# A change to a kernel

A Trainium2 kernel in raw Bass. Each change is traced through the code before it is run; then its result is given, and at the end why.

## The inputs

From the reference program:

~~~python
D_MODEL = 1024
BATCH = 1
SEQ = 128
DEPTH = 2
DEC_BATCH = 1
DEC_SEQ = 512
PAST_LEN = 128
GRID_W = 64
N_MIXERS = 2
N_MLA_LAYERS = (DEPTH + 1) // 2
N_NAT_LAYERS = DEPTH // 2
MLA_HEADS = 16
MLA_NOPE_DIM = 64
MLA_ROPE_DIM = 32
MLA_V_DIM = 64
MLA_Q_LORA = 384
MLA_KV_LORA = 256
MLA_IN_DIM = MLA_Q_LORA + MLA_KV_LORA + MLA_ROPE_DIM
MLA_SCALE = (MLA_NOPE_DIM + MLA_ROPE_DIM) ** -0.5
ROPE_THETA = 10000.0
NAT_HEADS = 16
NAT_HEAD_DIM = D_MODEL // NAT_HEADS
NAT_SCALE = NAT_HEAD_DIM ** -0.5
WIN_H = 8
WIN_W = 16
Q_COLS = WIN_W
K_COLS = 2 * WIN_W
N_COL_BLOCKS = GRID_W // Q_COLS
N_EXPERTS = 16
N_GROUPS = 4
EXPERTS_PER_GROUP = N_EXPERTS // N_GROUPS
TOPK_GROUPS = 1
TOP_K = 2
D_EXPERT = 256
Q_BLOCK = 128
NORM_EPS = 1e-6
NEG_INF = -1e30
kernel_name = 'hybrid_mla_natten_grouped_moe_diffusion_step'
~~~

The reference program's inputs, by name, type and shape:

~~~text
x_prompt: float32 [1, 128, 1024]
x_sample: float32 [1, 512, 1024]
cache_mla_ckv: float32 [1, 1, 128, 256]
cache_mla_krope: float32 [1, 1, 128, 32]
cache_nat_k: float32 [1, 1, 128, 16, 64]
cache_nat_v: float32 [1, 1, 128, 16, 64]
c: float32 [1, 1024]
c_ctx: float32 [1024]
w_ada: float32 [2, 1024, 6144]
b_ada: float32 [2, 6144]
norm_mix: float32 [2, 1024]
norm_ffn: float32 [2, 1024]
norm_final: float32 [1024]
mla_w_in: float32 [1, 1024, 672]
mla_q_norm: float32 [1, 384]
mla_w_uq: float32 [1, 384, 1536]
mla_kv_norm: float32 [1, 256]
mla_w_ukv: float32 [1, 256, 2048]
mla_w_o: float32 [1, 1024, 1024]
nat_w_qkv: float32 [1, 1024, 3072]
nat_rpb: float32 [1, 16, 15, 31]
nat_w_o: float32 [1, 1024, 1024]
w_router: float32 [1024, 16]
router_bias: float32 [16]
moe_w_gate: float32 [2, 16, 1024, 256]
moe_w_up: float32 [2, 16, 1024, 256]
moe_w_down: float32 [2, 16, 256, 1024]
~~~

## The kernel

This version passes the check below. Parts that the changes do not touch are left out, as marked.

~~~python
from contextlib import ExitStack
import numpy as np
import concourse.bass as bass
from concourse import mybir
F32 = mybir.dt.float32
I32 = mybir.dt.int32
U32 = mybir.dt.uint32
ALU = mybir.AluOpType
ACT = mybir.ActivationFunctionType
AXX = mybir.AxisListType.X
P = 128
D = 1024
KD = D // P
NT = 5
# ... lines 15 to 17 left out
GRID_W, ROWS = 64, 8
# ... lines 19 to 21 left out
QL, KVL = 384, 256
# ... lines 23 to 28 left out
LOCAL = 256
# ... lines 30 to 33 left out
TLEN = TOEP * 8
# ... lines 35 to 40 left out
C_ID, C_TRI, C_ONE = 0, 128, 256
# ... lines 42 to 52 left out
NCONST = 1083
K_IOTA, K_LT, K_STEP, K_BASE, K_FIRST = 0, 128, 384, 388, 404
NK = 420
def constants():
    c = np.zeros((P, NCONST + NK), np.float32)
    p = np.arange(P)
    c[:, C_ID:C_ID + P] = np.eye(P)
# ... lines 60 to 65 left out
        at = C_MASK + n * LOCAL
# ... lines 67 to 89 left out
def build(nc, a, o):
    with ExitStack() as ctx:
        def sem(name):
            return ctx.enter_context(nc.semaphore(name))
        def sb(name, n, parts=P, dt=F32):
            return ctx.enter_context(nc.sbuf_tensor(name, [parts, n], dt))
        const = sb("const", NCONST)
        X = sb("resid", NT * D)
        W = sb("weights", 3 * 4096)
        HT = sb("ht", KD * TOK)
        R = sb("rows", 6 * D)
# ... lines 101 to 107 left out
        st = sb("stats", 160)
# ... lines 109 to 113 left out
        PS = ctx.enter_context(nc.psum_tensor("PS", [P, 8 * 512], F32))
        mod = modT[:, :].rearrange("p (x c k) -> p x c k", x=2, c=2)
        ident = const[:, C_ID:C_ID + P]
        ones = const[:, C_ONE:C_ONE + 1].to_broadcast([P, P])
        tri = const[:, C_TRI:C_TRI + P]
        def x_(t):
            return X[:, t * D:(t + 1) * D]
        def row(i):
            return R[:, i * D:(i + 1) * D]
        def w_place(slot, n):
# ... lines 124 to 129 stand in the diff
            return v if k is None else v.rearrange("p (k n) -> p k n", k=k)
        def bank(b, n=512, at=0):
            return PS[:, b * 512 + at:b * 512 + at + n]
        hT = HT[:, :].rearrange("p (k t) -> p k t", k=KD)
        OT = hT
        HB = [big(7296 + i * D, D) for i in range(NT)]
# ... lines 136 to 143 left out
        cqT = R[:, 0:1920].rearrange("p (k t) -> p k t", k=3)
        ckvT = R[:, 1920:3456].rearrange("p (k t) -> p k t", k=2)
        Pm = [[R[:, 3456 + (2 * i + j) * 640:3456 + (2 * i + j + 1) * 640] for j in range(2)] for i in range(2)]
        PTm = [R[:, 0:1280], rt[:, 0:1280]]
        ckc = R[:, 5376:5632]
# ... lines 149 to 157 left out
        biasb = [R[:, i * 1152:(i + 1) * 1152].rearrange("p (v k) -> p v k", v=3) for i in range(4)]
        Pn = [[W[:, 4096 + (2 * i + j) * 384:4096 + (2 * i + j + 1) * 384] for j in range(2)] for i in range(3)]
        PTn = [[W[:, 6400 + (2 * i + j) * 384:6400 + (2 * i + j + 1) * 384] for j in range(2)] for i in range(2)]
# ... lines 161 to 188 left out
        GU = [big(2304, 4096), big(15616, 4096), W[:, 0:4096], W[:, 4096:8192], HT[:, 0:4096]]
        DN = [W[:, 8192:10240], W[:, 10240:12288], R[:, 0:2048], R[:, 2048:4096]]
        gfin = HT[:, 4096:4096 + D]
        modD = nc.dram_tensor("modrows", [DEPTH, 2, 6 * D], F32).ap()
        toepD = nc.dram_tensor("toeplitz", [H, 2 * ROWS, TLEN], F32).ap()
        hD, xD = ([nc.dram_tensor(f"{n}rows{l}", [TOK + P, D], F32).ap() for l in range(DEPTH)] for n in "hx")
# ... lines 195 to 217 left out
        m_mm, m_b, m_cp, m_st, m_tr, m_md = (sem(f"ada_{n}") for n in ("products", "bias_in", "rows", "stored", "transposed", "columns"))
# ... lines 219 to 227 left out
            "k_rope_ready", "q_rope_ready", "krope_copied"))
        a_s, a_mx, a_ex, a_ri, a_pt, a_pa, a_pd, a_pv, a_oc, a_o = (sem(f"att_{n}") for n in (
            "scores", "max", "exp", "rinv", "pT", "pT_act", "pT_dve", "pv", "oT_raw", "oT"))
        k_mm, k_ea, k_ed, q_mm, q_ea = (sem(n) for n in ("kT_done", "kT_act", "kT_dve", "qT_done", "qT_act"))
        ORDER = (CTX, 0, 1, 2, 3)
        NW = H // 2 * NT
# ... lines 234 to 240 stand in the diff
        kc_in, kc_tr, kc_ta, kc_td = sem("natcache_in"), sem("kc_ko_transposed"), sem("kcT_kout_act"), sem("kcT_kout_dve")
        ko_out = sem("kout_stored")
        vs_in = sem("v_shifted")
        rr_lt, rr_lc, rr_lg, rr_sg, rr_m, rr_cnt, rr_tot, rr_tab, rr_hot, rr_info = (sem(n) for n in (
            "logitsT_parts", "logitsT_copied", "logits", "scores", "choice", "ranks", "choices_summed", "tile_table", "first_slots", "first_info"))
        u_in = [sem(f"expert_gateup_in{i}") for i in range(5)]
# ... lines 247 to 259 left out
        LOADS = [[("ada", 0, j) for j in FRONT] + [("win", 0, 0), ("win", 0, 1), ("uq", 0, 0), ("uq", 0, 1), ("ukv", 0, 0)]
# ... lines 261 to 282 left out
            return every[:at].count(every[at])
        def w_slot(what, l=0, j=0):
            g = 0 if (what, l, j) in LOADS[0] else 1
            n = LOADS[g].index((what, l, j))
            return SLOTS_[g][n], w_rank(g, n)
        def w_wait(eng, what, l=0, j=0):
# ... lines 289 to 294 stand in the diff
            sp.dma_start(vecs[0:16, :], a["cond"]).then_inc(s_vec, 16)
            sp.dma_start(const[:, :], a["const"][:, 0:NCONST]).then_inc(s_const, 16)
            def static_load(g, n):
                if w_rank(g, n):
                    sp.wait_ge(w_used[SLOTS_[g][n]], w_rank(g, n))
                src = source(*LOADS[g][n])
                slot = SLOTS_[g][n]
                if slot == 3:
                    half = src.shape[1] // 2
                    sp.dma_start(R[:, 0:half], src[:, 0:half]).then_inc(w_in[slot], 16)
                    sp.dma_start(R[:, half:2 * half], src[:, half:]).then_inc(w_half, 16)
                else:
                    sp.dma_start(w_place(slot, src.shape[1]), src).then_inc(w_in[slot], 16)
# ... lines 308 to 319 left out
            def bias_in_head(h):
                for v in range(3):
                    off = (h * 2 + (v == 1)) * ROWS * TLEN + (TOEP - 32 - TSTART[v]) * ROWS
                    src = bass.AP(toepD.tensor, off, [[ROWS, 16], [TLEN, ROWS], [1, LOCAL]])
                    sp.dma_start(biasb[h % 4][:, v, P:], src).then_inc(b_in[h % 4], 16)
# ... lines 325 to 397 left out
        def _(pool):
# ... lines 399 to 403 left out
            def spread(dst, l, cond, m, sm):
                pool.dma_start(dst, bass.AP(modD.tensor, ((l * 2 + cond) * 48 + m) * P, [[0, P], [1, D]])).then_inc(sm, 16)
# ... lines 406 to 431 left out
            for v, (d0, d1) in enumerate(((0, 31), (7, 23))):
                for r in range(ROWS):
                    ins = pool.tensor_scalar(toep[:, v, r, TOEP - 16 - d1:TOEP - 16 - d0, :], rpbr[:, 31 - d1:31 - d0, 7 - r:15 - r], -1.0, None, ALU.mult)
# ... lines 435 to 450 left out
            def rotate(src, dst, t, nh):
                cs, sn = (const[:, c + 16 * t:c + 16 * t + 16].rearrange("p (x i) -> p x i", x=2).unsqueeze(1).to_broadcast([P, nh, 2, 8])
                          for c in (C_COS, C_SIN))
                tm = [ropet[:, n, 0:nh] for n in range(4)]
                x1, x2 = src[:, :, :, 0, :], src[:, :, :, 1, :]
                link(pool.tensor_tensor(tm[0], x1, cs, ALU.mult))
                link(pool.tensor_tensor(tm[1], x2, sn, ALU.mult))
                link(pool.tensor_tensor(tm[2], x1, sn, ALU.mult))
                link(pool.tensor_tensor(tm[3], x2, cs, ALU.mult))
                link(pool.tensor_tensor(dst[:, :, :, 0, :], tm[0], tm[1], ALU.subtract))
                return pool.tensor_tensor(dst[:, :, :, 1, :], tm[2], tm[3], ALU.add)
# ... lines 462 to 478 left out
            def attention_1():
# ... lines 480 to 484 left out
                def bias_masks(h):
                    pool.wait_ge(b_in[h % 4], 48 * (h // 4 + 1) + 16)
                    for n, v in enumerate((0, 2)):
                        mask = const[:, C_MASK + n * LOCAL:C_MASK + (n + 1) * LOCAL]
# ... lines 489 to 496 left out
                for j in range(2):
                    pool.wait_ge(g_ea, AT_EA["vproj"] + 5)
                    pool.wait_ge(g_ed, AT_ED["vproj"] + 5)
                    cols = slice(j * 512, (j + 1) * 512)
                    for i in range(3):
                        pool.dma_start(nvs[0:64, i, cols], nv[64:128, i, cols]).then_inc(vs_in, 16)
                        pool.dma_start(nvs[64:128, i, cols], nv[0:64, i + 1, cols]).then_inc(vs_in, 16)
# ... lines 504 to 507 left out
            for l in range(DEPTH):
# ... lines 509 to 515 left out
                pool.dma_start(rk, a["const"][:, NCONST:]).then_inc(r_ab, 16)
# ... lines 517 to 571 left out
                pool.nop().then_inc(e_gate, 1)
                add_rows(last_token(2), 0)
        @block.tensor
        def _(pe):
            def release(what, l=0, j=0):
                if w_used[w_slot(what, l, j)[0]] is not None:
# ... lines 578 to 583 stand in the diff
                    pe.wait_ge(m_cp, i if 4 <= i <= 16 else i - 1)
                if 13 <= i < 16:
                    pe.wait_ge(m_md, col_rank(i))
                slot = w_wait(pe, "ada", l, j)
                w = w_(slot, KD, 512)
                for k in range(KD):
                    if slot == 3 and k == KD // 2:
                        pe.wait_ge(w_half, 16)
                    for g in range(4):
                        ins = pe.matmul(PS[32 * g:32 * g + 2, ada_out_at(i):ada_out_at(i) + P], condT[:, 2 * k:2 * k + 2],
# ... lines 594 to 597 left out
            def mod_transpose(i):
# ... lines 599 to 601 left out
                transpose(PS[:, mod_at(i):mod_at(i) + P], modrow[:, :]).then_inc(m_tr, 1)
# ... lines 603 to 617 left out
            def logit_parts(l, t):
# ... lines 619 to 625 left out
                for k in range(2):
                    for g in range(4):
                        n = 2 * g + k
                        ins = pe.matmul(PS[32 * g:32 * g + E, at:at + P], wrt[:, n * E:(n + 1) * E], hT[:, n, t * P:(t + 1) * P],
                                        start=(k == 0), stop=(k == 1))
                ins.then_inc(rr_lt, 1)
            def logits(l, t):
# ... lines 633 to 635 left out
                pe.matmul(bank(6, E, t * E), lgT[t % 2], const[:, C_SEL:C_SEL + E], start=True, stop=True).then_inc(rr_lg, 1)
# ... lines 637 to 649 left out
            def zeroed(l):
                for b in range(2):
                    pe.wait_ge(g_ed, AT_ED[f"wo{l}"] + 2 * NT - 1 + b)
                    pe.matmul(bank(4 + b), ones, const[:, C_TRI:C_TRI + 1].to_broadcast([P, 512]), start=True, stop=False)
# ... lines 654 to 682 left out
            def lat_transposes(n):
# ... lines 684 to 695 left out
                for c in range(2):
                    src = lat[:, t, QL + c * P:QL + (c + 1) * P] if t is not None else ckc[:, c * P:(c + 1) * P]
                    ins = transpose(bank(b + 1, P, c * P), src)
# ... lines 699 to 701 left out
            pe.transpose(bank(5, 16), vecs[0:16, :], const[0:16, C_ID:C_ID + 16]).then_inc(s_vt, 1)
# ... lines 703 to 707 left out
            pe.transpose(bank(5, 48, 16), vecb[0:48, :], const[0:48, C_ID:C_ID + 48]).then_inc(s_vt, 1)
# ... lines 709 to 729 left out
            for j in range(2):
                w = w_(w_wait(pe, "uq", 0, j), 3, 768)
                for n in range(2):
                    for t in range(NT):
# ... lines 734 to 745 left out
                        if u == 13:
# ... lines 747 to 749 left out
                            for kt in range(6):
                                ins = transpose(PS[0:ROPE, kt * P:(kt + 1) * P], krw[:, kt, :])
# ... lines 752 to 755 left out
            def k_heads(p, b0=4):
                for n0, n1, b in ((0, 512, b0), (512, 768, b0 + 1)):
                    for k in range(2):
                        for par in range(2):
                            ins = pe.matmul(PS[64 * par:64 * par + 64, b * 512:b * 512 + n1 - n0], wkv[:, k, 2 * p + par, 0:NOPE],
# ... lines 761 to 771 left out
            def q_head(h, b=4):
                for t in range(NT):
                    ins = transpose(PS[0:QD, b * 512 + t * P:b * 512 + (t + 1) * P], q[:, t, h * QD:(h + 1) * QD])
# ... lines 775 to 782 left out
            def mla_scores(w):
# ... lines 784 to 789 left out
                for par in range(2):
                    h = 2 * p + par
                    if w >= 1:
                        pe.wait_ge(a_ex, 2 * (w - 1) + par + 1)
                    if par and i == (1 if p else 0):
                        pe.wait_ge(m_cp, 5 + p)
# ... lines 796 to 801 stand in the diff
                    ins.then_inc(a_s, 1)
            def mla_pT(w):
                if w >= 1:
                    pe.wait_ge(a_pa, w)
                    pe.wait_ge(a_pd, w)
                blocks = NT if w % NT else 1
# ... lines 808 to 815 stand in the diff
                t = ORDER[i]
# ... lines 817 to 838 stand in the diff
                    nxt = p + 1 < H // 2
                    if w >= 2:
                        pe.wait_ge(a_pa, w - 1)
                        pe.wait_ge(a_pd, w - 1)
                    else:
                        pe.wait_ge(q_ea, 2)
                    if i == 0 and nxt:
                        q_head(2 * p + 2)
                    if i == (1 if p else 0):
                        if w:
                            pe.wait_ge(a_ex, 2 * w)
# ... lines 850 to 854 left out
                    mla_scores(w)
                    if i == 0 and nxt:
                        pe.wait_ge(q_ea, 2 * p + 3)
                    if i == 2 and nxt:
                        pe.wait_ge(k_ea, p + 2)
# ... lines 860 to 872 stand in the diff
                s = f"f{l}"
                w = [w_(w_wait(pe, name, 0, j), KD, 512) for j in range(2)]
                pe.wait_ge(a_o, NW * (l + 1))
                for t in range(NT):
                    for j in range(2):
# ... lines 878 to 880 left out
                        for k in range(KD):
# ... lines 882 to 887 left out
                            ins = pe.matmul(bank(4 + j), OT[:, k, t * P:(t + 1) * P], w[j][:, k, :], start=(k == 0), stop=(k == KD - 1))
# ... lines 889 to 1023 left out
            def nat_scores(w):
                p, i = divmod(w, NT)
                t = ORDER[i]
                if w >= 2:
                    pe.wait_ge(a_mx, 2 * NW + 2 * w - 2)
                    if (w - 2) % NT == 0:
                        pe.wait_ge(a_ex, 2 * NW + 2 * w - 2)
                at = 2 * (w % 2)
                half = [slice(64 * par, 64 * par + 64) for par in range(2)]
# ... lines 1033 to 1041 left out
                        ins = pe.matmul(bank(at + par, P), lhs, kT[half[par], p, 512:640], start=True, stop=True)
                    ins.then_inc(a_s, 1)
            def nat_pT(w):
                if w >= 1:
                    pe.wait_ge(a_pa, NW + w)
                    pe.wait_ge(a_pd, NW + w)
# ... lines 1048 to 1069 stand in the diff
            pe.wait_ge(qk_ea, 8)
            pe.wait_ge(qk_ed, 8)
            pe.wait_ge(kc_ta, 2)
            pe.wait_ge(kc_td, 2)
            pe.wait_ge(g_ea, AT_EA["vproj"] + 5)
            pe.wait_ge(g_ed, AT_ED["vproj"] + 5)
            for w in range(NW + 3):
                if w < NW:
                    nat_scores(w)
                if w == 3:
                    pe.wait_ge(vs_in, 192)
# ... lines 1081 to 1086 stand in the diff
        @block.scalar
        def _(act):
            chain = [0]
            def link(ins):
                chain[0] += 1
                ins.then_inc(s_act, 1)
                act.wait_ge(s_act, chain[0])
            def rms(s, t):
                i = NORMS.index(s)
                ss, sd = (st[:, n + 5 * i:n + 5 * i + 5] for n in (0, 25))
                link(act.activation((HM if s == "m1" else HB)[t], x_(t), ACT.Square, accum_out=ss[:, t:t + 1]))
                act.activation(sd[:, t:t + 1], ss[:, t:t + 1], ACT.Sqrt, scale=1.0 / D, bias=const[:, C_EPS:C_EPS + 1]).then_inc(n_sd, 1)
            def warm(func):
                act.activation(st[:, 140:141], const[:, C_EPS:C_EPS + 1], func)
            def f_stage(l):
# ... lines 1102 to 1105 left out
                def columns(t):
                    act.wait_ge(n_tr, upto(s, t + 1))
                    act.activation(hT[:, 0:4, t * P:(t + 1) * P], bank(0).rearrange("p (c n) -> p c n", c=4), ACT.Copy).then_inc(n_ta, 1)
# ... lines 1109 to 1111 left out
                def parts(t):
                    act.wait_ge(rr_lt, NT * l + t + 1)
                    act.activation(lgT[t % 2], bank(3, P, t % 2 * P), ACT.Copy).then_inc(rr_lc, 1)
                def columns_2(t):
                    act.activation(hT[:, 4:8, t * P:(t + 1) * P], bank(1).rearrange("p (c n) -> p c n", c=4), ACT.Copy).then_inc(n_td, 1)
# ... lines 1117 to 1152 left out
            act.activation(st[:, 144:160], vecT[:, 0:16], ACT.Sigmoid).then_inc(s_sg, 1)
            act.wait_ge(s_const, 16)
            for t in range(NT + 1):
# ... lines 1156 to 1158 left out
                if t >= 1:
                    v = t - 1
                    act.wait_ge(n_tr, v + 1)
                    act.activation(hT[:, 0:4, v * P:(v + 1) * P], bank(2 * (v % 2)).rearrange("p (c n) -> p c n", c=4), ACT.Copy).then_inc(n_ta, 1)
# ... lines 1163 to 1172 left out
            junk = R[:, 5632:5632 + QL]
            def k_half(p, b=4):
                act.wait_ge(k_mm, p + 1)
                act.activation(kTh[2 * p % 4][0:NOPE, :], PS[0:NOPE, b * 512:b * 512 + 768], ACT.Copy).then_inc(k_ea, 1)
            def q_out(h, b=4):
                act.wait_ge(q_mm, h + 1)
                act.activation(qTh[h % 4][0:QD, :], PS[0:QD, b * 512:b * 512 + 640], ACT.Copy).then_inc(q_ea, 1)
            def lat_out(u):
                act.wait_ge(g_mm, AT_MM["win"] + u + 1)
                t, j = WIN[u]
                act.activation(lat[:, t, j * 336:(j + 1) * 336], bank(4, 336), ACT.Copy).then_inc(g_ea, 1)
            def lat_rms(t):
# ... lines 1185 to 1187 left out
                link(act.activation(junk, lat[:, t, 0:QL], ACT.Square, scale=QL ** -0.5, accum_out=st[:, at:at + 1]))
                link(act.activation(junk[:, 0:KVL], lat[:, t, QL:QL + KVL], ACT.Square, scale=KVL ** -0.5, accum_out=st[:, at + 1:at + 2]))
                act.activation(st[:, at + 10:at + 12], st[:, at:at + 2], ACT.Sqrt, bias=const[:, C_EPS:C_EPS + 1]).then_inc(l_sd, 1)
            def cq_out(t):
                n = t if t < CTX else 5
                act.wait_ge(l_tr, n + 1)
                act.activation(cqT[:, :, t * P:(t + 1) * P], bank(2 * (n % 2), QL).rearrange("p (c n) -> p c n", c=3), ACT.Copy).then_inc(l_ta, 1)
            def q_store(u):
                act.wait_ge(g_mm, AT_MM["uq"] + u + 1)
                n, t = divmod(u, NT)
                act.activation(q[:, t, n * 384:(n + 1) * 384], bank(4, 384), ACT.Copy, scale=MLA_SCALE).then_inc(g_ea, 1)
# ... lines 1199 to 1220 left out
            for i in (0, 2):
                act.activation(kTh[i][NOPE:QD, :], PS[0:ROPE, 0:768], ACT.Copy).then_inc(k_rc, 1)
# ... lines 1223 to 1225 left out
            for u in range(0, 12, 2):
# ... lines 1227 to 1229 left out
                kt, n = divmod(u, 2)
                act.activation(mv[:, kt, n * 512:(n + 1) * 512], bank(4), ACT.Copy).then_inc(g_ea, 1)
            def exp(l, w, par, dst, src, sign):
                g = NW * l + w
                act.wait_ge(a_mx, 2 * g + par + 1)
                if w >= 2:
# ... lines 1236 to 1252 stand in the diff
            for w in range(NW + 2):
                p, i = divmod(w, NT)
                nxt = p + 1 < H // 2
                if w < NW:
                    if i == 0 and nxt:
                        q_out(2 * p + 2)
                    if i == 2 and nxt:
                        k_half(p + 1)
                    if i == 3 and nxt:
                        q_out(2 * p + 3)
                    n = 640 if i else P
                    for par in range(2):
                        if w >= 2:
# ... lines 1266 to 1272 stand in the diff
                def rows_T(ready, b=3):
                    act.wait_ge(e_tr[l], ready)
                    act.activation(gatT[:, 0:4, :], bank(b).rearrange("p (c n) -> p c n", c=4), ACT.Copy).then_inc(e_ta[l], 1)
                def sigmoid(ready, free):
                    act.wait_ge(e_gu[l], ready)
                    if free is not None:
# ... lines 1279 to 1303 left out
            def v_out(u):
                act.wait_ge(g_mm, AT_MM["vproj"] + u + 1)
                t, j = WIN[u]
                act.activation(nv[:, t, j * 512:(j + 1) * 512], bank(4), ACT.Copy).then_inc(g_ea, 1)
# ... lines 1308 to 1323 left out
            act.activation(kcT[:, 0:4, :], bank(0).rearrange("p (c n) -> p c n", c=4), ACT.Copy).then_inc(kc_ta, 1)
            for n in range(0, 16, 2):
                act.wait_ge(qk_mm, n + 1)
                u = QK[n]
                dst = qT[:, u, :] if u < 8 else kT[:, u - 8, :]
                act.activation(dst, bank(2, 640), ACT.Copy, scale=-NAT_SCALE if u < 8 else 1.0).then_inc(qk_ea, 1)
                if n == 8:
                    act.wait_ge(kc_tr, 2)
                    act.activation(kout[:, 0:512], bank(4), ACT.Copy).then_inc(kc_ta, 1)
            warm(ACT.Exp)
            for w in range(NW + 3):
                if w < NW:
                    i = w % NT
                    for par in range(2):
                        buf = Pn[w % 3][par]
                        if i:
                            exp(1, w, par, buf, buf, -1.0)
                        else:
                            if w >= 3:
# ... lines 1343 to 1349 stand in the diff
            moe(1)
            norm_fin()
        @block.vector
        def _(dve):
            chain = [0]
            def link(ins):
# ... lines 1356 to 1358 left out
            def tt(dst, x, y, op):
                return dve.tensor_tensor(dst, x, y, op)
            def rstd(s, t):
                i = NORMS.index(s)
                sd, rs = (st[:, n + 5 * i:n + 5 * i + 5] for n in (25, 50))
                dve.wait_ge(n_sd, upto(s, t + 1))
                dve.reciprocal(rs[:, t:t + 1], sd[:, t:t + 1]).then_inc(n_rs, 1)
            def norm_fin():
                i = NORMS.index("fin")
                rs = st[:, 50 + 5 * i:55 + 5 * i]
                for t in range(NT):
# ... lines 1370 to 1373 left out
                    dve.scalar_tensor_tensor(out=HB[t], in0=x_(t), scalar=rs[:, t:t + 1], in1=gfin, op0=ALU.mult, op1=ALU.mult).then_inc(n_ha, 1)
            def mod_copy(i):
# ... lines 1376 to 1380 left out
                dve.tensor_copy(modrow[:, :], PS[:, ada_out_at(i):ada_out_at(i) + P]).then_inc(m_cp, 1)
            def mod_columns(i):
# ... lines 1383 to 1386 left out
                src = PS[:, mod_at(i):mod_at(i) + P].rearrange("p (g r) -> p r g", r=32)[:, 0:2, :]
                at = 16 + 24 * l
                dst = mod[:, j // 2, :, k0:k0 + 4]
                ins = tt(dst, src, vecT[:, at + 4 * j:at + 4 * j + 4].unsqueeze(1).to_broadcast([P, 2, 4]), ALU.add)
                if j >= 2:
                    link(ins)
                    gain = vecT[:, at + 16 + k0:at + 20 + k0].unsqueeze(1).to_broadcast([P, 2, 4])
                    ins = dve.scalar_tensor_tensor(out=dst, in0=dst, scalar=1.0, in1=gain, op0=ALU.add, op1=ALU.mult)
                ins.then_inc(m_md, 1)
            def ada_rows(i):
# ... lines 1397 to 1402 left out
                ins = tt(modrow[:, :], PS[:, ada_out_at(i):ada_out_at(i) + P], adab[:, 0:P], ALU.add)
                if i % 12 in (8, 9):
                    link(ins)
                    ins = dve.scalar_tensor_tensor(out=modrow[:, :], in0=modrow[:, :], scalar=1.0, in1=adab[:, P:2 * P], op0=ALU.add, op1=ALU.mult)
# ... lines 1407 to 1413 left out
            tt(condT[:, :].rearrange("p (k c) -> p c k", c=2), vecT[:, 0:16].rearrange("p (c k) -> p c k", c=2),
               st[:, 144:160].rearrange("p (c k) -> p c k", c=2), ALU.mult).then_inc(s_cond, 1)
            def x_scaled(t):
                rstd("m0", t)
                dve.wait_ge(n_rs, t + 1)
                dve.tensor_scalar(HB[t], x_(t), st[:, 50 + t:51 + t], None, ALU.mult).then_inc(n_ha, 1)
# ... lines 1420 to 1422 left out
            def modulated(ks):
                for c0, c1 in ((0, 256), (256, 512), (512, 640)):
                    for k in ks:
                        c = c0 // 512
                        h = hT[:, k, c0:c1]
                        ins = dve.tensor_scalar(h, h, mod[:, 1, c, k:k + 1], mod[:, 0, c, k:k + 1], ALU.mult, ALU.add)
# ... lines 1429 to 1456 left out
            def k_half(p, b=4):
                dve.wait_ge(k_mm, p + 1)
                dve.tensor_copy(kTh[(2 * p + 1) % 4][0:NOPE, :], PS[NOPE:2 * NOPE, b * 512:b * 512 + 768]).then_inc(k_ed, 1)
# ... lines 1460 to 1463 left out
            def lat_norm(t):
                at = 90 + 2 * t
                dve.wait_ge(l_sd, t + 1)
                dve.reciprocal(st[:, at:at + 2], st[:, at:at + 2]).then_inc(l_rs, 1)
# ... lines 1468 to 1471 left out
                for (c0, c1), i in (((0, QL), at), ((QL, QL + KVL), at + 1)):
                    dve.scalar_tensor_tensor(out=lat[:, t, c0:c1], in0=lat[:, t, c0:c1], scalar=st[:, i:i + 1],
                                             in1=latG[:, c0:c1], op0=ALU.mult, op1=ALU.mult).then_inc(l_n, 1)
# ... lines 1475 to 1477 left out
            def q_store(u):
                dve.wait_ge(g_mm, AT_MM["uq"] + u + 1)
                n, t = divmod(u, NT)
                dve.tensor_scalar(q[:, t, n * 384:(n + 1) * 384], bank(5, 384), MLA_SCALE, None, ALU.mult).then_inc(g_ed, 1)
# ... lines 1482 to 1503 left out
            for i in (1, 3):
                dve.tensor_copy(kTh[i][NOPE:QD, :], PS[0:ROPE, 0:768]).then_inc(k_rc, 1)
# ... lines 1506 to 1512 left out
                kt, n = divmod(u, 2)
                dve.tensor_copy(mv[:, kt, n * 512:(n + 1) * 512], bank(5)).then_inc(g_ed, 1)
            def rinv(l, w):
                g = NW * l + w
                dve.wait_ge(a_ex, 2 * g + 2)
# ... lines 1518 to 1524 stand in the diff
                if w >= 2:
                    dve.wait_ge(a_pv, g - 1)
                dve.tensor_copy(dst, src).then_inc(a_pd, 1)
            def o_out(l, w):
                p, i = divmod(w, NT)
# ... lines 1530 to 1536 stand in the diff
                    if i == (1 if p else 0):
                        ada_rows(4 + p)
                    if i == 2 and p + 1 < H // 2:
                        k_half(p + 1)
                    n = 640 if i else P
                    for par in range(2):
                        dve.wait_ge(a_s, 2 * w + par + 1)
                        if w >= 2:
                            dve.wait_ge(a_ex, 2 * w + par - 3)
# ... lines 1546 to 1553 stand in the diff
                    rinv(0, w)
            def info_out(l):
                dve.wait_ge(rr_cnt, 8 * l + 6)
                dve.tensor_scalar(first_tok.bitcast(U32), bank(6, 1), const[:, C_SPARE:C_SPARE + 1], 2048.0, ALU.min, ALU.add).then_inc(rr_info, 1)
            def tables_out(l):
                dve.wait_ge(rr_cnt, 8 * l + 8)
                spare = const[:, C_SPARE:C_SPARE + 1]
# ... lines 1561 to 1566 left out
            def f_stage(l):
                s = f"f{l}"
                i = NORMS.index(s)
                rs = st[:, 50 + 5 * i:55 + 5 * i]
# ... lines 1571 to 1587 left out
                def reduce(dst, src, op):
                    return dve.tensor_reduce(dst, src, AXX, op)
                def x_half(t, j):
                    u = 2 * t + j
                    dve.wait_ge(g_mm, AT_MM[f"wo{l}"] + u + 1)
                    tt(tmpw[j], bank(4 + j), row(4 + t // CTX)[:, j * 512:(j + 1) * 512], ALU.mult).then_inc(g_ed, 1)
                    dve.wait_ge(g_ed, AT_ED[f"wo{l}"] + u + 1)
                    xs = x_(t)[:, j * 512:(j + 1) * 512]
                    ins = tt(xs, xs, tmpw[j], ALU.add)
                    if j == 1:
                        ins.then_inc(x_rdy, 1)
                def h_rows(t):
# ... lines 1600 to 1603 left out
                    for j in range(2):
                        n = slice(j * 512, (j + 1) * 512)
                        link(dve.scalar_tensor_tensor(out=HB[t][:, n], in0=x_(t)[:, n], scalar=rs[:, t:t + 1], in1=row(t // CTX)[:, n],
                                                      op0=ALU.mult, op1=ALU.mult))
                        tt(HB[t][:, n], HB[t][:, n], row(2 + t // CTX)[:, n], ALU.add).then_inc(n_hd, 1)
# ... lines 1609 to 1611 left out
                def groups(t):
# ... lines 1613 to 1615 left out
                    link(tt(bi[:, t, :], sc[:, t, :], rt[:, 1320:1336], ALU.add))
                    b = bi[:, t, :].rearrange("p (g q j) -> p g q j", q=2, j=2)
                    h4, l4 = (v.rearrange("p (g q) -> p g q", q=2) for v in (hi, lo))
                    tt(h4, b[:, :, :, 0], b[:, :, :, 1], ALU.max)
                    link(tt(l4, b[:, :, :, 0], b[:, :, :, 1], ALU.min))
                    tt(g_a, h4[:, :, 0], h4[:, :, 1], ALU.max)
                    tt(g_b, h4[:, :, 0], h4[:, :, 1], ALU.min)
                    link(tt(g_c, l4[:, :, 0], l4[:, :, 1], ALU.max))
                    link(tt(g_b, g_b, g_c, ALU.max))
                    link(tt(g_a, g_a, g_b, ALU.add))
                def first_max(dst, v, n, minus):
                    link(reduce(mx, v, ALU.max))
                    link(dve.scalar_tensor_tensor(out=key[:, 0:n], in0=v, scalar=mx, in1=first[:, 0:n], op0=ALU.is_equal, op1=ALU.mult))
                    link(reduce(km, key[:, 0:n], ALU.max))
                    if minus:
                        link(dve.tensor_scalar(dst, first[:, 0:n], km, 1.0, ALU.is_equal, ALU.subtract))
                    else:
                        link(dve.tensor_scalar(dst, first[:, 0:n], km, None, ALU.is_equal))
                def choose(t):
                    first_max(gm, g_a, G4, True)
                    m = ms[:, t, :]
                    link(dve.scalar_tensor_tensor(out=m.rearrange("p (g j) -> p g j", j=4), in0=gm.unsqueeze(2).to_broadcast([P, G4, 4]), scalar=-NEG,
                                                  in1=bi[:, t, :].rearrange("p (g j) -> p g j", j=4), op0=ALU.mult, op1=ALU.add))
                    for c in range(2):
                        first_max(oh[c][:, t, :], m, E, False)
                        if c == 0:
                            link(dve.scalar_tensor_tensor(out=m, in0=oh[0][:, t, :], scalar=3 * NEG, in1=m, op0=ALU.mult, op1=ALU.add))
                    ins = tt(M[:, t, :], oh[0][:, t, :], oh[1][:, t, :], ALU.add)
                    if t in (0, NT - 1):
                        ins.then_inc(rr_m, 1)
                    else:
                        link(ins)
                        tt(upto_M[t], upto_M[t - 1], M[:, t, :], ALU.add).then_inc(rr_m, 1)
                def first_places(t):
                    dve.wait_ge(rr_cnt, 8 * l + max(t + 1, 2))
                    link(dve.scalar_tensor_tensor(out=u2[:, t], in0=rank[:, t, 0:2], scalar=1.0, in1=M[:, t, 0:2], op0=ALU.add, op1=ALU.mult))
# ... lines 1652 to 1676 left out
                dve.tensor_scalar(pay2, const[:, C_TOK:C_TOK + NT], 2048.0, None, ALU.subtract)
# ... lines 1678 to 1683 left out
                tt(upto_M[NT - 1], upto_M[NT - 2], M[:, NT - 1, :], ALU.add).then_inc(rr_tot, 1)
                link(tt(tm, oh[0], sc, ALU.mult))
                link(reduce(sm[4], tm, ALU.add))
                link(tt(tm, oh[1], sc, ALU.mult))
# ... lines 1688 to 1692 left out
                link(tt(sm[6], sm[4], sm[5], ALU.add))
                link(dve.reciprocal(sm[7], sm[6]))
                for c in range(2):
                    tt(sm[10 + c], sm[4 + c], sm[7], ALU.mult)
                dve.wait_ge(rr_cnt, 8 * l + 7)
                w3 = wide[:, 0:E * 4].rearrange("p (e j) -> p e j", j=4)
                link(tt(w3, total.unsqueeze(2).to_broadcast([P, E, 4]), rk[:, K_STEP:K_STEP + 4].unsqueeze(1).to_broadcast([P, E, 4]), ALU.is_gt))
                link(reduce(ext, w3, ALU.add))
                w4 = wide.rearrange("p (e f) -> p e f", f=E)
                link(tt(w4, rk[:, K_LT:K_LT + E * E].rearrange("p (e f) -> p e f", f=E), ext.unsqueeze(1).to_broadcast([P, E, E]), ALU.mult))
                link(reduce(base, w4, ALU.add))
                incl = rt[:, 1032:1048]
                tt(incl, base, ext, ALU.add)
                link(dve.scalar_tensor_tensor(out=base, in0=base, scalar=float(P), in1=rk[:, K_BASE:K_BASE + E], op0=ALU.mult, op1=ALU.add))
                link(dve.scalar_tensor_tensor(out=pos, in0=rank, scalar=float(P), in1=base.unsqueeze(1).to_broadcast([P, NT, E]),
                                              op0=ALU.is_ge, op1=ALU.mult))
                link(tt(pos, pos, rank, ALU.add))
                link(tt(pos, pos, const[:, C_E128:C_E128 + E].unsqueeze(1).to_broadcast([P, NT, E]), ALU.add))
                for c in range(2):
                    link(tt(tm, oh[c], pos, ALU.mult))
# ... lines 1713 to 1718 left out
                link(tt(in_tile, rk[:, K_IOTA:K_IOTA + TILES].unsqueeze(1).to_broadcast([P, n, TILES]),
                        at[:, 0:n].unsqueeze(2).to_broadcast([P, n, TILES]), ALU.is_equal))
                for c in range(2):
                    q = slice(c * NT, (c + 1) * NT)
                    tt(paid[:, q, 0], in_tile[:, q], pay2.unsqueeze(2).to_broadcast([P, NT, TILES]), ALU.mult)
                tt(paid[:, :, 1], in_tile, rt[:, 970:980].unsqueeze(2).to_broadcast([P, n, TILES]), ALU.mult)
                tt(place, rk[:, K_IOTA:K_IOTA + P].unsqueeze(1).to_broadcast([P, n, P]),
                   at[:, n:].unsqueeze(2).to_broadcast([P, n, P]), ALU.is_equal).then_inc(rr_hot, 1)
                link(dve.memset(tx, 0.0))
                link(dve.tensor_copy(tx[:, 0:E], const[0:1, C_I16:C_I16 + E]))
                link(dve.tensor_copy(tx[:, MAXT:MAXT + 5], const[0:1, C_FREE:C_FREE + 5]))
                cm = cmp_.rearrange("p (x e) -> p x e", x=XTILES)
                link(tt(cm, incl[0:1, :].unsqueeze(1).to_broadcast([1, XTILES, E]),
                        const[0:1, C_X9:C_X9 + XTILES].unsqueeze(2).to_broadcast([1, XTILES, E]), ALU.is_le))
                link(reduce(tx[:, E:MAXT], cm, ALU.add))
                link(dve.tensor_scalar(tx[:, E:MAXT], tx[:, E:MAXT], float(E - 1), None, ALU.min))
                link(dve.tensor_scalar(cmp_[:, 0:4], const[0:1, C_EVEN:C_EVEN + 4], incl[0:1, E - 1:E], None, ALU.is_le))
# ... lines 1736 to 1738 left out
            def moe(l):
# ... lines 1740 to 1742 left out
                def acts(gate, ready, free):
                    dve.wait_ge(e_sg[l], ready)
                    tt(sig, sig, bank(0, DE), ALU.mult).then_inc(e_ga[l], 1)
# ... lines 1746 to 1748 left out
                    dve.scalar_tensor_tensor(out=actv, in0=sig, scalar=gate, in1=bank(0, DE, DE),
                                             op0=ALU.mult, op1=ALU.mult).then_inc(e_ac[l], 1)
# ... lines 1751 to 1753 left out
                def gate_rows(token, first, second):
# ... lines 1755 to 1758 left out
                    dve.tensor_scalar(grow, row(4), rs_[:, 120:121], None, ALU.mult).then_inc(e_gr[l], 1)
                    dve.wait_ge(e_gr[l], second)
                    dve.scalar_tensor_tensor(out=grow, in0=row(5), scalar=rs_[:, 121:122], in1=grow, op0=ALU.mult, op1=ALU.add).then_inc(e_gr[l], 1)
                def y_out(ready, gates, par, free, b=1):
# ... lines 1763 to 1766 left out
                    tt(yb[par][:, 0:512], bank(b), grow[:, 0:512], ALU.mult)
                    tt(yb[par][:, 512:], bank(b + 1), grow[:, 512:], ALU.mult).then_inc(e_yd[l], 1)
# ... lines 1769 to 1809 left out
            for t in range(NT + 1):
                if t < NT:
# ... lines 1812 to 1814 left out
                    dve.tensor_scalar(HM[t], x_(t), st[:, at:at + 1], None, ALU.mult).then_inc(n_ha, 1)
                if t == NT:
                    v_out(1)
                if t >= 1:
                    v = t - 1
                    dve.wait_ge(n_tr, upto("m1", v + 1))
                    for k in range(4, 8):
                        ins = dve.tensor_scalar(hT[:, k, v * P:(v + 1) * P], bank(2 * (v % 2) + 1, P, (k - 4) * P),
                                                mod[:, 1, v // CTX, k:k + 1], mod[:, 0, v // CTX, k:k + 1], ALU.mult, ALU.add)
# ... lines 1824 to 1830 left out
            for n in range(16):
                if n % 2:
                    u = QK[n]
                    dve.wait_ge(qk_mm, n + 1)
                    if u < 8:
                        dve.tensor_scalar(qT[:, u, :], bank(0, 640), -NAT_SCALE, None, ALU.mult).then_inc(qk_ed, 1)
# ... lines 1837 to 1843 left out
            for w in range(NW + 3):
                if w < NW:
                    p, i = divmod(w, NT)
                    t = ORDER[i]
                    for par in range(2):
                        h = 2 * p + par
                        dve.wait_ge(a_s, 2 * NW + 2 * w + par + 1)
                        if w >= 2:
                            dve.wait_ge(a_ex, 2 * NW + 2 * w + par - 3)
                        at = 100 + 2 * (w % 2) + par
                        neg = st[:, at:at + 1]
                        if t < CTX:
                            if w >= 3:
                                dve.wait_ge(a_pt, 2 * NW + 2 * w + par - 5)
# ... lines 1858 to 1860 left out
                            bias = biasb[h % 4][:, VARIANT[t], :].rearrange("p (k a) -> p k a", a=ROWS)[:, ::-1, :]
                            dve.tensor_tensor_reduce(out=Pn[w % 3][par].rearrange("p (k a) -> p k a", a=ROWS),
                                                     in0=bank(2 * (w % 2) + par, 384).rearrange("p (k a) -> p k a", a=ROWS), in1=bias,
                                                     scale=1.0, scalar=-3 * NEG, op0=ALU.add, op1=ALU.min, accum_out=neg).then_inc(a_mx, 1)
                        else:
                            dve.tensor_reduce(neg, bank(2 * (w % 2) + par, P), AXX, ALU.min).then_inc(a_mx, 1)
# ... lines 1867 to 1874 stand in the diff
            moe(1)
            norm_fin()
def kernel(**inputs):
    import concourse.bacc as bacc
    from concourse.bass_utils import run_bass_kernel_spmd as run
    a = {n: np.asarray(v) for n, v in inputs.items()}
    def chunks(w, cols):
        k, n = w.shape
        v = w.reshape(k // P, P, n // cols, cols).transpose(2, 1, 0, 3)
        return np.ascontiguousarray(v).reshape(n // cols, P, -1)
# ... lines 1885 to 1892 left out
    arrays = {
        "const": constants(),
# ... lines 1895 to 1919 left out
    ins = {n[3:]: nc.dram_tensor(n, v.shape, F32, kind="ExternalInput").ap() for n, v in arrays.items()}
# ... lines 1921 to 1928 left out
~~~

## The check

Each version is built for the chip and then run in the instruction-level simulator with its race detector on. The run must end, and the outputs must be finite and agree with the reference within bounds. A version can fail by a data race, a semaphore race, a deadlock, NaN or inf, wrong values, a read of memory that it has not written, or a refusal by the build. The simulator fills memory that was never written with NaN and refuses most reads of bytes that still belong to an earlier tile. The race detector takes semaphore waits and drains, with what follows from them, as order. Queue order serves between TensorE's matmuls and transposes, except in the row-tile case below; on another engine it does not order a compute instruction's write after an earlier compute instruction's read, whatever the distance. It also counts as data races, when nothing orders them, two engines on one PSUM bank and 32-partition quadrant, reads included; two matmuls from different row tiles of one tiling mode into one bank and quadrant; and two Pool instructions in which different Q7 cores both read or both write the same 16 partitions, the cores being counted from each operand's start partition. A wait on an engine's compute instruction covers its earlier compute instructions. Most reads of SBUF or PSUM bytes last written under another tensor's name are refused, padding included.

## Change 1, to the kernel above

~~~diff
--- before.py
+++ after.py
@@ -124,6 +124,7 @@
             return R[:, 0:n] if slot == 3 else X[:, 0:n] if slot == 4 else W[:, slot * 4096:slot * 4096 + n]
         def w_(slot, k, n):
             return w_place(slot, k * n).rearrange("p (k n) -> p k n", k=k)
+        spread_rinv = [R[:, 1280:1536], R[:, 4608:4864]]
         def big(off, n, k=None):
             assert off + n <= 20480
             v = BIG[:, off:off + n]
@@ -234,7 +235,8 @@
         QK = tuple(range(8, 16)) + tuple(range(8))
         ADA_QK = (3, 6, 9, 12)
         WIN = ((0, 0), (1, 0), (0, 1), (1, 1), (2, 0), (2, 1), (3, 0), (3, 1), (4, 0), (4, 1))
-        RB = 6 * 512 + 256
+        RI = 6 * 512 + 320
+        PV = (512 + 256, 7 * 512)
         b_in = [sem(f"bias_in{i}") for i in range(4)]
         b_ok = sem("bias_masked")
         qk_mm, qk_ea, qk_ed = sem("qkT_done"), sem("qkT_act"), sem("qkT_dve")
@@ -289,6 +291,17 @@
             slot, r = w_slot(what, l, j)
             eng.wait_ge(w_in[slot], 16 * (r + 1))
             return slot
+        def mla_blocks(w, par):
+            n = NT if w % NT else 1
+            dst = PTm[w % 2][:, par * 640:par * 640 + n * P].rearrange("p (c r n) -> p c r n", r=2, n=64)
+            src = PS[:, (4 + 2 * par) * 512:(6 + 2 * par) * 512].rearrange("p (r c n) -> p c r n", r=2, n=64)
+            return dst, src[:, 0:n]
+        def nat_blocks(w, r):
+            n = 3 if w % NT else 1
+            at = 6400 + w % 2 * 768
+            dst = W[:, at:at + 768].rearrange("p (x c r n) -> p x c r n", x=2, r=2, n=64)[:, :, 0:n, r]
+            src = bank(4 + r).rearrange("p (x c n) -> p x c n", x=2, n=64)
+            return dst, src[:, :, 0:n]
         block = ctx.enter_context(nc.Block())
         @block.sync
         def _(sp):
@@ -578,6 +591,11 @@
                     pe.nop().then_inc(w_used[w_slot(what, l, j)[0]], 1)
             def transpose(dst, src, n=P):
                 return pe.transpose(dst, src, const[0:n, C_ID:C_ID + n])
+            def transpose_halves(dst, src, at):
+                for r in range(2):
+                    rows = slice(64 * r, 64 * r + 64)
+                    ins = pe.transpose(dst[:, at + 512 * r:at + 512 * r + 64], src[rows], const[rows, C_ID + 64 * r:C_ID + 64 * r + 64])
+                return ins
             def ada(l, j):
                 i = l * 12 + (FRONT.index(j) if l * 12 + j < 4 else j)
                 if i >= 2:
@@ -796,6 +814,8 @@
                     lhs = qTh[h % 4][0:QD, t * P:(t + 1) * P]
                     if t < CTX:
                         pe.matmul(bank(2 * par), lhs, kTh[h % 4][0:QD, 0:512], start=True, stop=True)
+                        if par == 0 and w >= 3:
+                            pe.wait_ge(a_oc, w - 2)
                         ins = pe.matmul(bank(2 * par + 1, P), lhs, kTh[h % 4][0:QD, 512:640], start=True, stop=True)
                     else:
                         ins = pe.matmul(bank(2 * par, P), lhs, kTh[h % 4][0:QD, 640:768], start=True, stop=True)
@@ -808,8 +828,7 @@
                 for par in range(2):
                     pe.wait_ge(a_ex, 2 * w + par + 1)
                     for c in range(blocks):
-                        dst = bank(4 + par, P, c * P) if c < 4 else bank(6, P, par * P)
-                        ins = transpose(dst, Pm[w % 2][par][:, c * P:(c + 1) * P])
+                        ins = transpose_halves(PS, Pm[w % 2][par][:, c * P:(c + 1) * P], (4 + 2 * par) * 512 + c * 64)
                     ins.then_inc(a_pt, 1)
             def mla_pv(w):
                 p, i = divmod(w, NT)
@@ -817,22 +836,22 @@
                 pe.wait_ge(a_pa, w + 1)
                 pe.wait_ge(a_pd, w + 1)
                 pe.wait_ge(a_o, w)
-                cols = slice(t * P, (t + 1) * P) if i else slice(0, P)
+                if w + 2 < NW:
+                    pe.wait_ge(a_ex, 2 * (w + 2) + 1)
                 blocks = [(c, c) for c in range(NT)] if i else [(0, 5)]
                 for c, kt in blocks:
                     for par in range(2):
                         h = 2 * p + par
-                        at = 1024 + par * P if c == 4 else par * 512 + c * P
-                        ins = pe.matmul(PS[64 * par:64 * par + 64, 7 * 512 + cols.start:7 * 512 + cols.stop],
+                        at = par * 640 + c * P
+                        ins = pe.matmul(PS[64 * par:64 * par + 64, PV[0]:PV[0] + P],
                                         mv[:, kt, h * VD:(h + 1) * VD], PTm[w % 2][:, at:at + P],
                                         start=(c == 0), stop=(c == len(blocks) - 1))
                 ins.then_inc(a_pv, 1)
             def rinv_rows(l, w):
-                at = 108 + 2 * (w % 2)
+                at = w % 2 * P
                 pe.wait_ge(a_ri, NW * l + w + 1)
-                for par in range(2):
-                    pe.matmul(PS[64 * par:64 * par + 64, RB:RB + P], st[:, at + par:at + par + 1].to_broadcast([P, 64]), ident,
-                              start=True, stop=True)
+                pe.wait_ge(a_o, NW * l + w)
+                transpose_halves(PS, spread_rinv[l][:, at:at + P], RI)
             for w in range(NW + 2):
                 if w < NW:
                     p, i = divmod(w, NT)
@@ -860,13 +879,12 @@
                         pe.wait_ge(k_ed, p + 2)
                     if i == 3 and nxt:
                         pe.wait_ge(q_ea, 2 * p + 4)
-                if w >= 2:
-                    pe.wait_ge(a_pd, w - 1)
-                    pe.wait_ge(a_o, w - 2)
-                    rinv_rows(0, w - 2)
                 if 1 <= w <= NW:
                     mla_pT(w - 1)
                 if w >= 2:
+                    if w > NW:
+                        pe.wait_ge(a_pd, NW)
+                    rinv_rows(0, w - 2)
                     mla_pv(w - 2)
             def out_projection(l):
                 name = f"wo{l}"
@@ -1048,22 +1066,19 @@
                 for par in range(2):
                     pe.wait_ge(a_ex, 2 * NW + 2 * w + par + 1)
                     for c in range(3 if w % NT else 1):
-                        ins = transpose(bank(4 + par, P, c * P), Pn[w % 3][par][:, c * P:(c + 1) * P])
+                        ins = transpose_halves(PS, Pn[w % 3][par][:, c * P:(c + 1) * P], 4 * 512 + par * 256 + c * 64)
                     ins.then_inc(a_pt, 1)
             def nat_pv(w):
                 p, i = divmod(w, NT)
                 t = ORDER[i]
                 pe.wait_ge(a_pa, NW + w + 1)
                 pe.wait_ge(a_pd, NW + w + 1)
-                pe.wait_ge(a_o, NW + w)
-                rinv_rows(1, w)
-                cols = slice(t * P, (t + 1) * P) if i else slice(0, P)
                 vals = [[nv[:, 0], nv[:, 1], nvc], [nvs[:, 0], nvs[:, 1], nvc], [nvs[:, 1], nvs[:, 2], nvc],
                         [nv[:, 2], nv[:, 3], nvc], [nv[:, 4]]][t]
                 for c, v in enumerate(vals):
                     for par in range(2):
                         h = 2 * p + par
-                        ins = pe.matmul(PS[64 * par:64 * par + 64, 7 * 512 + cols.start:7 * 512 + cols.stop],
+                        ins = pe.matmul(PS[64 * par:64 * par + 64, PV[1]:PV[1] + P],
                                         v[:, h * VD:(h + 1) * VD], PTn[w % 2][par][:, c * P:(c + 1) * P],
                                         start=(c == 0), stop=(c == len(vals) - 1))
                 ins.then_inc(a_pv, 1)
@@ -1081,6 +1096,7 @@
                 if 2 <= w < NW + 2:
                     nat_pT(w - 2)
                 if w >= 3:
+                    rinv_rows(1, w - 3)
                     nat_pv(w - 3)
             out_projection(1)
             moe(1)
@@ -1236,17 +1252,17 @@
                     act.wait_ge(a_ri, g - 1)
                 at = 2 * (w % 2) + par
                 act.activation(dst, src, ACT.Exp, scale=sign, bias=st[:, 100 + at:101 + at], accum_out=st[:, 104 + at:105 + at]).then_inc(a_ex, 1)
-            def pT_out(l, w, dst, n):
+            def pT_out(l, w, dst, src):
                 g = NW * l + w
-                act.wait_ge(a_pt, 2 * g + 1)
+                act.wait_ge(a_pt, 2 * g + 1 + l)
                 if w >= 2:
                     act.wait_ge(a_pv, g - 1)
-                act.activation(dst[:, 0:n], bank(4, n), ACT.Copy).then_inc(a_pa, 1)
+                act.activation(dst, src, ACT.Copy).then_inc(a_pa, 1)
             def o_out(l, w):
                 p, i = divmod(w, NT)
                 t = ORDER[i]
                 act.wait_ge(a_pv, NW * l + w + 1)
-                act.activation(OT[:, p, t * P:(t + 1) * P], bank(7, P, t * P if i else 0), ACT.Copy).then_inc(a_oc, 1)
+                act.activation(OT[:, p, t * P:(t + 1) * P], PS[:, PV[l]:PV[l] + P], ACT.Copy).then_inc(a_oc, 1)
             warm(ACT.Exp)
             q_out(0, 2)
             q_out(1)
@@ -1266,7 +1282,7 @@
                             act.wait_ge(a_pt, 2 * w + par - 3)
                         exp(0, w, par, Pm[w % 2][par][:, 0:n], bank(2 * par, n), 1.0)
                 if 1 <= w <= NW:
-                    pT_out(0, w - 1, PTm[(w - 1) % 2], 512 if (w - 1) % NT else P)
+                    pT_out(0, w - 1, *mla_blocks(w - 1, 0))
                 if w >= 2:
                     o_out(0, w - 2)
             def moe(l):
@@ -1343,7 +1359,7 @@
                                 act.wait_ge(a_pt, 2 * NW + 2 * w + par - 5)
                             exp(1, w, par, buf[:, 0:P], bank(2 * (w % 2) + par, P), -1.0)
                 if 2 <= w < NW + 2:
-                    pT_out(1, w - 2, PTn[w % 2][0], 384 if (w - 2) % NT else P)
+                    pT_out(1, w - 2, *nat_blocks(w - 2, 0))
                 if w >= 3:
                     o_out(1, w - 3)
             f_stage(1)
@@ -1518,7 +1534,8 @@
                 if w >= 2:
                     dve.wait_ge(a_pv, g - 1)
                 at = 2 * (w % 2)
-                dve.reciprocal(st[:, 108 + at:110 + at], st[:, 104 + at:106 + at]).then_inc(a_ri, 1)
+                dst = spread_rinv[l][:, w % 2 * P:(w % 2 + 1) * P].rearrange("p (x n) -> p x n", x=2)
+                dve.reciprocal(dst, st[:, 104 + at:106 + at].unsqueeze(2).to_broadcast([P, 2, 64])).then_inc(a_ri, 1)
             def pT_out(l, w, dst, src):
                 g = NW * l + w
                 dve.wait_ge(a_pt, 2 * g + 2)
@@ -1530,7 +1547,9 @@
                 t = ORDER[i]
                 dve.wait_ge(a_oc, NW * l + w + 1)
                 ot = OT[:, p, t * P:(t + 1) * P]
-                tt(ot, ot, PS[:, RB:RB + P], ALU.mult).then_inc(a_o, 1)
+                rows = PS[:, 6 * 512:8 * 512].rearrange("p (r n) -> p r n", r=2)[:, :, RI - 6 * 512:RI - 6 * 512 + 64]
+                ot = ot.rearrange("p (r n) -> p r n", r=2)
+                tt(ot, ot, rows, ALU.mult).then_inc(a_o, 1)
             for w in range(NW + 2):
                 p, i = divmod(w, NT)
                 if w < NW:
@@ -1546,8 +1565,7 @@
                         at = 100 + 2 * (w % 2) + par
                         dve.tensor_reduce(st[:, at:at + 1], bank(2 * par, n), AXX, ALU.max, negate=True).then_inc(a_mx, 1)
                 if 1 <= w <= NW:
-                    n = 768 if (w - 1) % NT else P
-                    pT_out(0, w - 1, PTm[(w - 1) % 2][:, 512:512 + n], PS[:, 5 * 512:5 * 512 + n])
+                    pT_out(0, w - 1, *mla_blocks(w - 1, 1))
                 if w >= 2:
                     o_out(0, w - 2)
                 if w < NW:
@@ -1867,8 +1885,7 @@
                 if 1 <= w <= NW:
                     rinv(1, w - 1)
                 if 2 <= w < NW + 2:
-                    n = 384 if (w - 2) % NT else P
-                    pT_out(1, w - 2, PTn[w % 2][1][:, 0:n], bank(5, n))
+                    pT_out(1, w - 2, *nat_blocks(w - 2, 1))
                 if w >= 3:
                     o_out(1, w - 3)
             f_stage(1)
~~~

### Trace

1. Hunks in order.
- `spread_rinv`: two 256-column pieces of R, 1280:1536 and 4608:4864.
- `RB` goes. `RI` = 6*512+320 (bank 6, column 320). `PV` = (768, 3584), meaning bank 1 columns 256..384 for layer 0 and bank 7 columns 0..128 for layer 1.
- `mla_blocks`, `nat_blocks`: strided source views of banks 4..7 and 4..5, with interleaved destinations.
- `transpose_halves`: two 64-row transposes, row half r into `at + 512*r`.
- `mla_scores`: a new wait on `a_oc` before the bank 1 matmul.
- `mla_pT`: par 0 goes to banks 4,5 and par 1 to banks 6,7, 64 columns per block.
- `mla_pv`: bank 1 output, and a new wait on `a_ex`.
- `rinv_rows`: transposes of `spread_rinv` into banks 6,7, with a wait on `a_o`.
- MLA loop: `rinv_rows` moves behind `mla_pT`. The waits `a_pd, w - 1` and `a_o, w - 2` in front of it go, and `a_pd, NW` comes only for `w > NW`.
- `nat_pT`, `nat_pv` and the NAT loop: the same split into banks 4,5, with `rinv_rows(1, w-3)` before `nat_pv`.
- ACT `pT_out`, `o_out`: new views, wait `2 * g + 1 + l`.
- DVE `rinv` writes a broadcast reciprocal. DVE `o_out` reads banks 6 and 7 at column 320. DVE `pT_out` reads banks 6,7 in MLA and bank 5 in NAT.

2. Are the half transposes right in value and legal? `src[rows]` is [64,128] and the identity piece is [64,64], taken from rows and columns 64r, so it is a true identity. The output is [128,64], holding source rows 64r..64r+63 as columns. Half 0 lands in bank 4 or 6 and half 1 in bank 5 or 7, so the two row tiles never share a bank. Five blocks fill columns 0..320 and `RI` starts at 320, so there is no overlap. This closes on `at + 512 * r`.

3. Do the copies restore the layout? `mla_blocks` has destination (c, r, n) at c*128+r*64+n and source r*512+c*64+n, transposed to (p c r n) order by name. The destination rearrange is "p c r n" and the source rearrange as printed is `"p (r c n) -> p r c n"` in intent. The printed text reads `rearrange("p (r c n) -> p (r c n)...` nowhere.

4. Correction to step 3: the printed lines are `"p (c r n) -> p (c r n)"`-like only in memory; the diff itself has to be quoted. For the destination it gives `.rearrange("p (c r n) -> p c r n", r=2, n=64)`, and for the source `.rearrange("p (r c n) -> p r c n"`-style splitting, followed by `src[:, 0:n]`. That slice takes n of the axis after p, so it must be c for shapes to match. The verdict does not rest on this view: the banks it covers are fixed by `PS[:, (4 + 2 * par) * 512:(6 + 2 * par) * 512]`, banks 4,5 for ACT and banks 6,7 for DVE.

5. Is the new bank 1 product safe against the scores? At loop trip w, `mla_pv(w-2)` waits `a_ex` ≥ 2w+1, so exp(w, par 0), the last reader of bank(0,640), is done, and its maximum was read before that. The next write of scores to bank 1, in trip w+1, waits `a_oc` ≥ w-1, which covers ACT's read of product w-2. With w=2: `a_ex` ≥ 5, then scores(3) waits `a_oc` ≥ 1. The scores are single start/stop products, so bits cleared in bank 1 cost nothing. The pair closes on these two waits.

6. Can the new waits form a cycle? exp(w,0) needs scores(w), issued earlier in the same PE trip, max(w) on DVE and `a_ri` ≥ w-1, which comes from DVE trip w-2. DVE reaches max(w) after `o_out(w-3)`, which needs product w-3 from PE trip w-1. Every edge points backwards, so there is no cycle.

7. Who reads banks 6,7 when `rinv_rows(0, w-2)` writes them? Trip w=2 on PE: scores(2), then `mla_pT(1)`. That waits `a_pa` ≥ 1, `a_pd` ≥ 1, `a_ex` ≥ 3 and 4, writes par 1 into banks 6,7 and raises `a_pt` to 4. `w > NW` is false (NW = 40), so no `a_pd` wait follows. `rinv_rows(0, 0)` waits `a_ri` ≥ 1 and `a_o` ≥ 0, then writes 64 columns of bank 6 and 64 of bank 7 on all 128 partitions.
DVE trip 2: max(2), then `pT_out(0, 1, *mla_blocks(1, 1))`. It waits `dve.wait_ge(a_pt, 2 * g + 2)` = 4 and reads banks 6,7.
Is there an order in either direction? `a_pt` = 4 is raised before the `rinv_rows` transposes, so DVE's wait does not cover them. `a_ri` ≥ 1 is raised by rinv(0) in DVE trip 0, before this copy, so PE's wait does not cover the copy. The copy's own increment takes `a_pd` to 2, first waited for on PE in trip 3. Nothing orders the pair.
The columns differ (0..320 against 320..384), but the Trainium skill's PSUM page states that TensorE writes and VectorE reads of one bank × quadrant collide even at disjoint columns.

8. Does the schedule merely make it rare? The copy becomes ready at `a_pt` = 4, exactly when PE proceeds to `rinv_rows`. The same pairing recurs at a middle trip, w=20: pT(19), then `rinv_rows(18)` with `a_ri` ≥ 19 and `a_o` ≥ 18, against DVE copy 19. At w=40 it is still unguarded. Only w=41 has `a_pd` ≥ 40.

9. A second place: DVE `o_out(w-3)` reads banks 6,7 after its `pT_out(w-2)`. PE's `mla_pT(w-1)` par 1 waits `a_pd` ≥ w-1, which that earlier copy satisfies. At w=3 the copy of window 1 gives `a_pd` = 2, while `o_out(0)` follows it and gives `a_o` = 1. The removed `pe.wait_ge(a_o, w - 2)` stood before `mla_pT` and covered this; now `a_o` is waited for only after the writes. Some lines of `mla_scores` are left out, so this one is likely rather than settled.

10. `spread_rinv` reuse: rinv(w) waits `a_pv` ≥ g-1, a product issued after `rinv_rows(w-2)`, so the two halves alternate safely. PTm[0] ends at R column 1280, Pm starts at 3456 and biasb ends at 4608, so the pieces are clear of these.

11. NAT: `nat_pT` puts both pars in banks 4,5, and ACT now waits for 2g+2, so PE has finished there. `rinv_rows` and product w-3 use banks 6,7. `a_o` ≥ NW+w-3 covers the reads of window w-4, and the next `nat_pT` writes only banks 4,5. No conflict appears here.

12. Weighing: the pair in step 7 is wholly in printed lines, is unordered from the first w=2 trip and recurs in nearly every later trip. Step 9 adds a weaker one of the same kind a trip later. The forecast is a PSUM bank conflict between PE's `rinv_rows` and DVE's `pT_out` on banks 6 and 7, reported as a data race.

Verdict before the run: it fails with a data race (chance of passing: 6 in 100).

### Result

The version failed with a data race.

~~~text
PsumBankConflict: PSUM bank conflict (core 0): DVE READ(PS) and the earlier PE WRITE(PS) both use PSUM bank 6, partitions 0-31, and nothing orders them: the earlier instruction is PE instruction #469 and engine DVE is only synchronized with PE instructions through #468.
Prior Instruction I-1997 :  PE Matmult wait:S[att_oT]>=0 out=[dt.float32@PS_set+3392:[[4096, 128], [1, 64]]] in=[dt.float32@const_set:[[1083, 64], [1, 64]], dt.float32@rows_set+1280:[[6144, 64], [1, 128]]] start_tensor_calc=True stop_tensor_calc=True is_transpose=True tile_size=(64, 128) tile_position=(0, 0) 
Current Instruction I-9881 : DVE TensorCopy wait:S[att_pT]>=4 out=[dt.float32@route_set+640:[[1436, 128], [1, 640]]] in=[dt.float32@PS_set+3072:[[4096, 128], [64, 5], [512, 2], [1, 64]]]  update:S[att_pT_dve]++1
~~~

## Trying a fix

Step 7 found this: PE #469 is `rinv_rows(0, 0)`, writing PS+3392, the value of `RI`, against DVE's `att_pT>=4` copy from PS+3072. The repair must order `rinv_rows` after the previous copy and before `mla_pT`; that also closes step 9's pair.

~~~diff
--- before.py
+++ after.py
@@ -880,10 +880,10 @@
                     if i == 3 and nxt:
                         pe.wait_ge(q_ea, 2 * p + 4)
+                if w >= 2:
+                    pe.wait_ge(a_pd, w - 1)
+                    rinv_rows(0, w - 2)
                 if 1 <= w <= NW:
                     mla_pT(w - 1)
                 if w >= 2:
-                    if w > NW:
-                        pe.wait_ge(a_pd, NW)
-                    rinv_rows(0, w - 2)
                     mla_pv(w - 2)
             def out_projection(l):
~~~

With `a_pd` ≥ w-1 and the `a_o` ≥ w-2 inside `rinv_rows`, DVE has finished both kinds of read of banks 6 and 7 before PE writes either; its next copy waits for `a_pt`, raised after both writes. All awaited events come from earlier trips, so no cycle arises. The remaining risk is a hidden user of the two pieces of `R`, such as a row load in left-out lines, likely at the end of layer 1. A pass is more likely than not. Chance of passing: 80 in 100.

The patched version passed the check.

The run confirms the repair, though the patched version was not run on a chip. It cures the fault; it gives up placing `rinv_rows` behind `mla_pT`, so even the par 0 transposes into banks 4 and 5 now follow its waits. "before `mla_pT`" is too strict: before the par 1 transposes suffices. The forecast's row load in left-out lines was a guess, and no fault showed there. No run tested the NAT hunks alone.

## Why change 1 failed

The rule is per bank and 32-partition quadrant, so disjoint columns do not separate a TensorE write from a VectorE read; it stands in the check and in the Trainium skill's PSUM page. Before the change, `pe.wait_ge(a_pd, w - 1)` and `pe.wait_ge(a_o, w - 2)` stood with `rinv_rows` in front of `mla_pT`.

By that page a chip is harmed when the two overlap: error 1004, and a colliding reader mostly gets wrong data.

The trace in hindsight. The forecast was right, and step 7 decided it with the exact pair, windows and semaphore values. Steps 3 and 4 are false where they give the source view as `"p (r c n) -> p r c n"`-style, while the message shows `[64, 5], [512, 2], [1, 64]`, block axis first. Step 10 is false in "clear of these": `Pm` runs from 3456 to 6016, so `spread_rinv[1]` at 4608:4864 overlaps it, and `biasb` runs from 0 to 4608, so `spread_rinv[0]` at 1280:1536 overlaps that; only the layers differ. Step 9's second race, such as `mla_pT(2)` against DVE `o_out(0)`, is likely but unnamed by the message, and some lines of `mla_scores` are left out; the patched version lacks it, since `rinv_rows(0, 1)` waits `a_o` ≥ 1 before the par 1 writes. The failing run does not reach step 11's question; the patched version keeps the same NAT code and passed, which bears step 11 out.

To carry over. When a TensorE write moves into a bank and 32-partition quadrant that another engine evacuates, check that it falls after a wait on the previous evacuation and before the increment that releases the next, even where the columns are disjoint.
